# GELU-gated multiply with hand-placed semaphores: uniform whole-tile opening loads, loads issued ahead of stores, and a final tile computed inside its own input buffer

A Trainium2 kernel in Tile, reviewed for correctness before it was run.

## The reference

~~~python
import numpy as np
from scipy.special import erf
def setup_inputs():
    batch, seq, dim = (32, 512, 2048)
    return {'x': np.random.randn(batch, seq, dim).astype(np.float32)}
def reference(x: np.ndarray) -> np.ndarray:
    half_dim = x.shape[-1] // 2
    x1, x2 = (x[..., :half_dim].copy(), x[..., half_dim:].copy())
    gelu_x1 = 0.5 * x1 * (1 + erf(x1 / np.sqrt(2)))
    return (gelu_x1 * x2).astype(np.float32)
import numpy as _np_drawn
_drawn = setup_inputs
def setup_inputs():
    _np_drawn.random.seed(182683824)
    return _drawn()
~~~

## The kernel before

This version passed the check below.

~~~python
from contextlib import ExitStack
import concourse.bass as bass
import concourse.tile as tile
from concourse import bass_utils, mybir
from concourse._compat import with_exitstack
GELU = mybir.ActivationFunctionType.Gelu
@with_exitstack
def kernel_body(
    ctx: ExitStack,
    tc: tile.TileContext,
    x: bass.AP,
    out: bass.AP,
):
    nc = tc.nc
    P = nc.NUM_PARTITIONS
    x_flat = x.flatten_outer_dims()
    out_flat = out.flatten_outer_dims()
    n_rows, dim = x_flat.shape
    half = dim // 2
    R = 8
    x_t = x_flat.rearrange("(n p r) d -> n p r d", p=P, r=R)
    o_t = out_flat.rearrange("(n p r) d -> n p r d", p=P, r=R)
    n_tiles = x_t.shape[0]
    x_bufs = [nc.alloc_sbuf_tensor(f"x{k}_tile", [P, R, dim], x.dtype) for k in range(2)]
    o_bufs = [nc.alloc_sbuf_tensor(f"o{k}_tile", [P, R, half], out.dtype) for k in range(2)]
    first = [nc.alloc_semaphore(f"first{j}") for j in range(2)]
    ready = [nc.alloc_semaphore(f"ready{k}") for k in range(2)]
    gelu_done = nc.alloc_semaphore("gelu_done")
    mul_done = nc.alloc_semaphore("mul_done")
    tail_stored = nc.alloc_semaphore("tail_stored")
    opened = nc.alloc_semaphore("opened")
    scrap = nc.alloc_sbuf_tensor("scrap_tile", [8, 128], x.dtype)
    n = {sem.name: 0 for sem in [*first, *ready, gelu_done, mul_done, tail_stored, opened]}
    def counted(ins, sem, by):
        ins.then_inc(sem, by)
        n[sem.name] += by
    def load(i, rows, sem):
        ins = nc.sync.dma_start(out=x_bufs[i % 2][:, rows, :], in_=x_t[i][:, rows, :])
        counted(ins, sem, 16)
        return ins
    def store(queue, i, rows, sem):
        queue.wait_ge(mul_done, n[mul_done.name])
        counted(
            queue.dma_start(out=o_t[i][:, rows, :], in_=o_bufs[i % 2][:, rows, :]), sem, 16
        )
    opening = nc.scalar.dma_start(out=scrap[:, :], in_=x_t[0][:8, 0, :128])
    counted(opening, opened, 16)
    for ins in (
        opening,
        load(0, slice(0, 4), first[0]),
        load(0, slice(4, 8), first[1]),
        load(1, slice(0, 8), ready[1]),
    ):
        tc.no_tile_sem_insts.add(ins.ins.name)
    tc.close()
    tc.compile()
    for i in range(n_tiles):
        k = i % 2
        last = i == n_tiles - 1
        pieces = i == 0 or last
        steps = ((0, 2), (2, 4), (4, 8)) if pieces else ((0, 5), (5, 8))
        for lo, hi in steps:
            rows = slice(lo, hi)
            if i == 0 and lo % 4 == 0:
                nc.scalar.wait_ge(first[lo // 4], 16)
            elif lo == 0:
                nc.scalar.wait_ge(ready[k], n[ready[k].name])
            counted(
                nc.scalar.activation(
                    out=o_bufs[k][:, rows, :], in_=x_bufs[k][:, rows, :half], func=GELU
                ),
                gelu_done,
                1,
            )
            nc.vector.wait_ge(gelu_done, n[gelu_done.name])
            counted(
                nc.vector.tensor_mul(
                    out=o_bufs[k][:, rows, :],
                    in0=o_bufs[k][:, rows, :],
                    in1=x_bufs[k][:, rows, half:],
                ),
                mul_done,
                1,
            )
            if pieces and hi % 4 == 0:
                if last:
                    store(nc.sync, i, slice(hi - 4, hi), tail_stored)
                else:
                    store(nc.scalar, i, slice(hi - 4, hi), ready[k])
        if not pieces:
            if i == n_tiles - 2:
                store(nc.sync, i, slice(0, R), tail_stored)
            else:
                store(nc.scalar, i, slice(0, R), ready[k])
        if i + 2 < n_tiles:
            nc.sync.wait_ge(mul_done, n[mul_done.name])
            load(i + 2, slice(0, R), ready[k])
    nc.scalar.wait_ge(opened, 16)
    nc.scalar.drain()
    for sem in (*first, *ready, opened):
        nc.scalar.sem_clear(sem)
    nc.vector.drain()
    nc.vector.sem_clear(gelu_done)
    nc.sync.sem_clear(mul_done)
    nc.sync.wait_ge(tail_stored, n[tail_stored.name]).then_inc(
        tail_stored, -n[tail_stored.name]
    )
_INS = ['x']
_OUTS = [((32, 512, 1024), 'float32')]
def kernel(**inputs):
    import numpy as _np
    import concourse.bacc as _bacc
    import concourse.tile as _tile
    from concourse import mybir as _mybir
    from concourse.bass_utils import run_bass_kernel_spmd as _run
    nc = _bacc.Bacc("TRN2", target_bir_lowering=False, num_devices=1)
    arrays, args = {}, []
    for name in _INS:
        a = _np.ascontiguousarray(inputs[name])
        if a.dtype.kind in "iu":
            a = a.astype(_np.int64)
        arrays[f"in_{name}_dram"] = a
        args.append(nc.dram_tensor(f"in_{name}_dram", a.shape, _mybir.dt.from_np(a.dtype), kind="ExternalInput").ap())
    for i, (shape, dtype) in enumerate(_OUTS):
        dt = _mybir.dt.from_np(_np.dtype(dtype))
        args.append(nc.dram_tensor(f"out_{i}_dram", shape, dt, kind="ExternalOutput").ap())
    with _tile.TileContext(nc) as tc:
        kernel_body(tc, *args)
    r = _run(nc, [arrays], core_ids=[0])
    got = tuple(r.results[0][f"out_{i}_dram"] for i in range(len(_OUTS)))
    return got[0]
~~~

## The change

The kernel computes gelu(x1) * x2 over 16 tiles of [128, 8, 2048] with two input buffers, two output buffers and explicit semaphores. This version drops the split first load and its two semaphores, so every tile is loaded whole and waits on `ready[k]`. The last tile no longer waits for the store of tile 13 to free an output buffer: it runs GELU in place in its input buffer and packs the product into the front of that buffer. Tile 13's store therefore moves to `tail_stored`, which the sync queue collects at the end.

~~~diff
--- before.py
+++ after.py
@@ -22,83 +22,76 @@
     o_t = out_flat.rearrange("(n p r) d -> n p r d", p=P, r=R)
     n_tiles = x_t.shape[0]
     x_bufs = [nc.alloc_sbuf_tensor(f"x{k}_tile", [P, R, dim], x.dtype) for k in range(2)]
     o_bufs = [nc.alloc_sbuf_tensor(f"o{k}_tile", [P, R, half], out.dtype) for k in range(2)]
-    first = [nc.alloc_semaphore(f"first{j}") for j in range(2)]
     ready = [nc.alloc_semaphore(f"ready{k}") for k in range(2)]
     gelu_done = nc.alloc_semaphore("gelu_done")
     mul_done = nc.alloc_semaphore("mul_done")
     tail_stored = nc.alloc_semaphore("tail_stored")
     opened = nc.alloc_semaphore("opened")
     scrap = nc.alloc_sbuf_tensor("scrap_tile", [8, 128], x.dtype)
-    n = {sem.name: 0 for sem in [*first, *ready, gelu_done, mul_done, tail_stored, opened]}
+    n = {sem.name: 0 for sem in [*ready, gelu_done, mul_done, tail_stored, opened]}
     def counted(ins, sem, by):
         ins.then_inc(sem, by)
         n[sem.name] += by
-    def load(i, rows, sem):
-        ins = nc.sync.dma_start(out=x_bufs[i % 2][:, rows, :], in_=x_t[i][:, rows, :])
-        counted(ins, sem, 16)
+    def load(i):
+        ins = nc.sync.dma_start(out=x_bufs[i % 2][:, :, :], in_=x_t[i])
+        counted(ins, ready[i % 2], 16)
         return ins
-    def store(queue, i, rows, sem):
+    def store(queue, i, rows, from_, sem):
         queue.wait_ge(mul_done, n[mul_done.name])
-        counted(
-            queue.dma_start(out=o_t[i][:, rows, :], in_=o_bufs[i % 2][:, rows, :]), sem, 16
-        )
+        counted(queue.dma_start(out=o_t[i][:, rows, :], in_=from_[:, rows, :]), sem, 16)
     opening = nc.scalar.dma_start(out=scrap[:, :], in_=x_t[0][:8, 0, :128])
     counted(opening, opened, 16)
     for ins in (
         opening,
-        load(0, slice(0, 4), first[0]),
-        load(0, slice(4, 8), first[1]),
-        load(1, slice(0, 8), ready[1]),
+        load(0),
+        load(1),
     ):
         tc.no_tile_sem_insts.add(ins.ins.name)
     tc.close()
     tc.compile()
+    packed = x_bufs[(n_tiles - 1) % 2][:, :, :].rearrange("p r d -> p (r d)")
+    packed = packed[:, : R * half].rearrange("p (r d) -> p r d", d=half)
     for i in range(n_tiles):
         k = i % 2
+        x_buf = x_bufs[k]
         last = i == n_tiles - 1
-        pieces = i == 0 or last
-        steps = ((0, 2), (2, 4), (4, 8)) if pieces else ((0, 5), (5, 8))
-        for lo, hi in steps:
+        made = packed if last else o_bufs[k][:, :, :]
+        for lo, hi in ((0, 2), (2, 4), (4, 8)) if last else ((0, 5), (5, 8)):
             rows = slice(lo, hi)
-            if i == 0 and lo % 4 == 0:
-                nc.scalar.wait_ge(first[lo // 4], 16)
-            elif lo == 0:
+            if lo == 0:
                 nc.scalar.wait_ge(ready[k], n[ready[k].name])
+            gelu = x_buf[:, rows, :half] if last else made[:, rows, :]
             counted(
-                nc.scalar.activation(
-                    out=o_bufs[k][:, rows, :], in_=x_bufs[k][:, rows, :half], func=GELU
-                ),
+                nc.scalar.activation(out=gelu, in_=x_buf[:, rows, :half], func=GELU),
                 gelu_done,
                 1,
             )
+            if last:
+                nc.vector.wait_ge(mul_done, n[mul_done.name])
             nc.vector.wait_ge(gelu_done, n[gelu_done.name])
             counted(
                 nc.vector.tensor_mul(
-                    out=o_bufs[k][:, rows, :],
-                    in0=o_bufs[k][:, rows, :],
-                    in1=x_bufs[k][:, rows, half:],
+                    out=made[:, rows, :], in0=gelu, in1=x_buf[:, rows, half:]
                 ),
                 mul_done,
                 1,
             )
-            if pieces and hi % 4 == 0:
-                if last:
-                    store(nc.sync, i, slice(hi - 4, hi), tail_stored)
-                else:
-                    store(nc.scalar, i, slice(hi - 4, hi), ready[k])
-        if not pieces:
-            if i == n_tiles - 2:
-                store(nc.sync, i, slice(0, R), tail_stored)
-            else:
-                store(nc.scalar, i, slice(0, R), ready[k])
+            if last and hi % 4 == 0:
+                store(nc.sync, i, slice(hi - 4, hi), made, tail_stored)
         if i + 2 < n_tiles:
             nc.sync.wait_ge(mul_done, n[mul_done.name])
-            load(i + 2, slice(0, R), ready[k])
+            load(i + 2)
+        if i < n_tiles - 3:
+            store(nc.scalar, i, slice(0, R), made, ready[k])
+        elif i == n_tiles - 3:
+            store(nc.scalar, i, slice(0, R), made, tail_stored)
+        elif i == n_tiles - 2:
+            store(nc.sync, i, slice(0, R), made, tail_stored)
     nc.scalar.wait_ge(opened, 16)
     nc.scalar.drain()
-    for sem in (*first, *ready, opened):
+    for sem in (*ready, opened):
         nc.scalar.sem_clear(sem)
     nc.vector.drain()
     nc.vector.sem_clear(gelu_done)
     nc.sync.sem_clear(mul_done)
~~~

## The check

The check is the build for the chip, then a run in the instruction-level simulator with its race detector on. The run must end, and the outputs must be finite and agree with the reference within bounds. The ways it can end:

A. it passes
B. a data race: two accesses to the same memory (SBUF, PSUM or DRAM) that nothing orders, a PSUM bank conflict among them
C. a semaphore race: a wait that different increments can meet, or an increment or clear that is not ordered with a wait and can change what the wait sees
D. deadlock or hang: instructions wait on each other for ever, whether the build finds the cycle, the simulator stops, or the run times out
E. NaN or inf turns up in an output or on the way
F. wrong values: finite, but they differ from the reference by more than the check allows
G. a read of memory that was never written or still holds another tile's data, or an access out of bounds
H. the build refuses the kernel: no space, an operand or instruction that the hardware rules do not allow, or a check of the builder such as low-precision accumulation
I. the chip stops the program with an error

## The review, before the run

There are 16384 / (128·8) = 16 tiles, so tiles 13, 14 and 15 take the special paths. Tile 15 uses k = 1, and `packed` is also built on `x_bufs[1]`.

**Least trusted place: the packed last tile.** Offsets below are fp32 elements per partition. Input row r holds GELU data at [2048r, 2048r+1024) and x2 in the next 1024. Packed row r is [1024r, 1024r+1024).

- Piece (0,2): the multiply reads [0,4096) and writes [0,2048). Output row 0 lies exactly on its in0. Output row 1 covers [1024,2048), which is in1 of row 0. Each of those elements is read 1024 elements before it is overwritten. An fp32 `tensor_tensor` has only the one-element-per-cycle mode (the Trainium skill, "VectorE: DVE Perf Modes"), so no second port writes ahead. Reading everything before writing gives the same values.
- Piece (2,4): the multiply writes [2048,4096), which the previous multiply read, and reads [4096,8192). `nc.vector.wait_ge(mul_done, n[mul_done.name])` makes it wait for that previous multiply.
- Piece (4,8): it writes [4096,8192), read by piece (2,4), and reads [8192,16384). The same wait orders it.
- ScalarE running ahead: GELU of rows 2–3 spans [4096,7168) while the first multiply stays inside [0,4096). GELU of rows 4–7 spans [8192,15360) while the second stays inside [2048,8192). Even the bounding ranges are disjoint.
- Multiply writes over earlier GELU writes are ordered by `nc.vector.wait_ge(gelu_done, ...)`.
- Stores: rows 0–3 read [0,4096) after piece (2,4); the last multiply then writes only [4096,8192). Rows 4–7 follow the final multiply.

**Input buffers.** `load(i + 2)` waits on sync for tile i's final `mul_done`. That count implies the multiplies finished and, through `gelu_done`, the GELU reads too. VectorE's reads of x2 are ordered after the load through ScalarE's `ready` wait and `gelu_done`, as before.

**Output buffers.** Tile i waits for the whole of `ready[k]`, which includes store i−2 for i ≤ 14. Tile 13 waits for store 11, and tile 14 for store 12. Store 13 is not in `ready[1]`, but tile 15 never writes `o_bufs[1]`.

**Counts.**
- `ready[0]`: 16 at tile 0, then +32 per trip (load and store), 48 at tile 2. Final: 8 loads + 7 stores = 240, waited in full at tile 14.
- `ready[1]`: 8 loads + 6 stores = 224, waited in full at tile 15.
- Each wait needs every increment issued so far. The next load on that semaphore needs a later `mul_done`, and the next store follows on the same scalar queue. No partial DMA counts can satisfy a wait, so swapping load and store in program order is harmless.
- `tail_stored`: store 13, store 14 and two final stores make 64. There is a single wait, for all 64, followed by −64.
- `gelu_done` and `mul_done`: 15·2 + 3 = 33 each.

**Clears.** ScalarE has waited for the full `ready` totals and `opened` before clearing. VectorE has waited for the last `gelu_done`. Sync clears `mul_done` after waiting for 33; the new VectorE waits precede the last multiply, and ScalarE's last such wait precedes the GELU of tile 14. All are ordered before the clear.

**Deadlock.** Sync at trip i needs only multiplies of tile i. ScalarE's `ready` wait at tile i+1 needs load i+1 and, up to tile 14, store i−1, both issued on earlier trips. VectorE's wait on its own semaphore names only earlier multiplies.

**Shapes and space.** Merging `r d`, slicing 8192 and splitting by 1024 is contiguous. Buffers are 128 + 64 KiB plus 512 bytes per partition, unchanged. Every piece's rows are written before being read, and the steps cover rows 0–7.

**Numerics.** In-place GELU yields the same fp32 values as before.

The residual doubts are a builder or back-end objection to the partly overlapping operands of piece (0,2), or a detector coarser than the ranges above.

A 90%, B 3%, C 2%, D 1%, E 0.3%, F 1%, G 0.5%, H 2%, I 0.2%.

Forecast: A.

## The result

The version passed the check. It also gave the right result on a Trainium2 chip.

## Why

There are 16384 / (128·8) = 16 tiles, so the last is tile 15. It computes in `x_bufs[1]`, and `packed` covers the first 8192 elements per partition of that same buffer. Offsets below are fp32 elements per partition.

**Overlap inside one multiply.** For rows 0–1 the output is [0,2048). Its second row falls on [1024,2048), which is `in1` of row 0. Element 1024+c is read at step c and written at step 1024+c, so in streaming order the read comes first. The Trainium skill, "VectorE: DVE Perf Modes", says `tensor_tensor` has no mode that lets a second port write half a tensor ahead, and that fp32 stays at one element per cycle. The correct outputs in the simulator and on the chip agree with that.

**Overlap between the three multiplies.** The second writes [2048,4096), which the first read. The third writes [4096,8192), which the second read. `nc.vector.wait_ge(mul_done, n[mul_done.name])` orders both pairs. It stands before the `counted` call of its own multiply, so it asks for 30, 31 and 32, all from earlier multiplies. Placed after that count and before the instruction, it would have asked for an increment only VectorE's next instruction could give, and VectorE would have stopped (not run). Walking the pieces from high rows to low would have overwritten inputs of rows 2–3 before they were read (not run).

**ScalarE running ahead.** GELU of rows 2–3 touches 4096 and up while the first multiply stays below 4096. GELU of rows 4–7 touches 8192 and up while the second stays below 8192. Every multiply waits on `gelu_done`, so it cannot overwrite a GELU input or result too early.

**Output buffers.** Tile 14 writes `o_bufs[0]`, whose previous store is tile 12's. The test `i < n_tiles - 3` is true for 12, so that store counts into `ready[0]`, and tile 14's wait for 240 (8 loads and 7 stores) includes it. Had the test sent store 12 to `tail_stored` as well, tile 14 could have overwritten bytes still being read (not run). Store 13 may leave `ready[1]` because tile 15 never writes `o_bufs[1]`.

**Input buffers.** `load(i + 2)` follows `nc.sync.wait_ge(mul_done, n[mul_done.name])`, which covers every multiply of tile i and, through `gelu_done`, every GELU read. Moving this load ahead of the store in the code changes nothing in that order.

**Shared counts.** Loads and stores share `ready[k]`, but each wait asks for all increments issued so far. The next load on that semaphore needs multiplies that come after the wait, and the next store follows on ScalarE's own queue. Partial completions of a later DMA therefore cannot meet an earlier wait.

**The end.** `tail_stored` gets four stores, 64 in all, waited once. ScalarE has already waited for 240 and 224 when it clears `ready`. Sync has waited for 33 on `mul_done` before clearing it. VectorE's new waits on it precede the multiply that gives the 33rd increment, and ScalarE's last wait on it precedes tile 14's GELU.

**Not settled.** No run omits the new VectorE wait, so whether the race detector or the chip needs it is unknown. The hazard there is a write after a read on one engine. Speed is not shown either.

## On a chip

A simulator pass does not by itself show that silicon streams a partly overlapping multiply in plain ascending order; the Trainium skill, "VectorE: DVE Perf Modes", reports overlapping fp32 copies going wrong on trn2 in the two-port mode, which `tensor_tensor` lacks. The right result on the chip supports the order used here, but nothing shown says how many runs it covers or tests the multiplies without their wait.

## The review in hindsight

The forecast was right. The deciding step was to write the packed tile as element ranges: "Output row 1 covers [1024,2048), which is in1 of row 0. Each of those elements is read 1024 elements before it is overwritten." That was then tied to the lack of a two-port mode for `tensor_tensor`, which is one point where the layout could have failed.

The second deciding step was to follow the stores to the buffers they free: "Tile 13 waits for store 11, and tile 14 for store 12", and "tile 15 never writes `o_bufs[1]`". Together with the totals of 240, 224, 64 and 33, this covered the reuse of the output buffers and the counts behind the clears.

The doubts it kept, a refusal of the overlapping operands and a detector coarser than the ranges, did not come true. No real flaw was found in the argument.

## What to carry to other kernels

When a result is packed into the buffer that holds its inputs, write every piece's read and write ranges in elements, and check the order both within one instruction and between consecutive ones. Within one instruction, check whether the engine mode can write through a second port ahead of its reads. When a store's completion is moved to another semaphore, find the next writer of the buffer it reads and confirm that this writer still waits for it or does not exist.
